# A change to a kernel

A Trainium2 kernel in raw Bass. Each change is traced through the code before it is run; then its result is given, and at the end why.

## The inputs

From the reference program:

~~~python
D_MODEL = 1024
BATCH = 1
SEQ = 1024
DEPTH = 2
GRID_W = 64
CTX_LEN = 256
Q_BLOCK = 128
ROPE_THETA = 10000.0
EPS = 1e-6
N_EVEN = (DEPTH + 1) // 2
N_ODD = DEPTH // 2
A_HEADS = 8
A_Q_LORA = 256
A_KV_LORA = 128
A_NOPE = 64
A_ROPE = 32
A_QK = A_NOPE + A_ROPE
A_V = 64
A_WIDTH = A_HEADS * A_V
B_HEADS = 4
B_D = 64
B_V = 2 * B_D
B_WIDTH = B_HEADS * B_V
E_SIZES = (A_Q_LORA, A_KV_LORA, A_ROPE, A_WIDTH,
           2 * B_HEADS * B_D, 2 * B_HEADS * B_D, B_WIDTH, B_WIDTH)
E_IN = sum(E_SIZES)
E_MIX = A_WIDTH + B_WIDTH
C_HEADS = 8
C_KV_HEADS = 2
C_HD = 128
C_WIDTH = C_HEADS * C_HD
O_SIZES = (C_WIDTH, C_KV_HEADS * C_HD, C_KV_HEADS * C_HD, C_WIDTH)
O_IN = sum(O_SIZES)
kernel_name = 'hybrid_mla_diff_gqa_prefix_trunk'
_drawn_inputs = setup_inputs
def setup_inputs(seed: int = 0) -> dict:
    key = jax.random.key(seed)
    ks = iter(jax.random.split(key, 40))
    def nrm(shape, scale):
        return jax.random.normal(next(ks), shape, jnp.float32) * scale
    def gain(shape):
        return 1.0 + nrm(shape, 0.05)
    D = D_MODEL
    NE, NO = N_EVEN, N_ODD
    inputs = {}
    inputs['x'] = nrm((BATCH, SEQ, D), 1.0)
    inputs['c'] = nrm((BATCH, D), 1.0)
    inputs['ctx'] = nrm((BATCH, CTX_LEN, D), 1.0)
    inputs['c_ctx'] = nrm((D,), 1.0)
    inputs['e_norm_g'] = gain((NE, D))
    inputs['e_w_mod'] = nrm((NE, D, 3 * D), 0.5 * D ** -0.5)
    inputs['e_b_mod'] = nrm((NE, 3 * D), 0.02)
    inputs['e_w_in'] = nrm((NE, D, E_IN), D ** -0.5)
    inputs['a_g_cq'] = gain((NE, A_Q_LORA))
    inputs['a_w_uq'] = nrm((NE, A_Q_LORA, A_HEADS * A_QK), A_Q_LORA ** -0.5)
    inputs['a_g_ckv'] = gain((NE, A_KV_LORA))
    inputs['a_w_ukv'] = nrm((NE, A_KV_LORA, A_HEADS * (A_NOPE + A_V)), A_KV_LORA ** -0.5)
    inputs['a_g_qn'] = gain((NE, A_QK))
    inputs['a_g_kn'] = gain((NE, A_QK))
    inputs['b_g_qn'] = gain((NE, B_D))
    inputs['b_g_kn'] = gain((NE, B_D))
    inputs['b_lam_q1'] = nrm((NE, B_D), 0.1)
    inputs['b_lam_k1'] = nrm((NE, B_D), 0.1)
    inputs['b_lam_q2'] = nrm((NE, B_D), 0.1)
    inputs['b_lam_k2'] = nrm((NE, B_D), 0.1)
    inputs['b_g_out'] = gain((NE, B_V))
    inputs['e_w_out'] = nrm((NE, E_MIX, D), E_MIX ** -0.5)
    inputs['o_norm_g'] = gain((NO, D))
    inputs['o_w_mod'] = nrm((NO, D, 3 * D), 0.5 * D ** -0.5)
    inputs['o_b_mod'] = nrm((NO, 3 * D), 0.02)
    inputs['o_w_in'] = nrm((NO, D, O_IN), D ** -0.5)
    inputs['c_g_qn'] = gain((NO, C_HD))
    inputs['c_g_kn'] = gain((NO, C_HD))
    inputs['o_w_out'] = nrm((NO, C_WIDTH, D), C_WIDTH ** -0.5)
    return inputs
def setup_inputs(seed=0):
    import zlib
    import numpy as np
    out = dict(_drawn_inputs(seed))
    spreads = {}
    factors = {'ctx': 4.675,
     'e_norm_g': 8.0,
     'e_b_mod': 4.424,
     'a_g_cq': 8.0,
     'a_w_uq': 5.027,
     'a_g_ckv': 8.0,
     'a_g_qn': 8.0,
     'a_g_kn': 8.0,
     'b_g_qn': 8.0,
     'b_g_kn': 8.0,
     'b_lam_q1': 8.0,
     'b_lam_q2': 8.0,
     'b_lam_k2': 8.0,
     'b_g_out': 8.0,
     'o_norm_g': 8.0,
     'o_b_mod': 8.0,
     'c_g_qn': 8.0,
     'c_g_kn': 8.0}
    for name, (base, spread) in spreads.items():
        noise = np.random.default_rng([zlib.crc32(name.encode()), seed]).standard_normal(out[name].shape)
        drawn = base * np.exp(spread * noise) if base else spread * noise
        out[name] = __import__('jax').numpy.asarray(drawn.astype(out[name].dtype))
    for name, factor in factors.items():
        out[name] = (out[name] * factor).astype(out[name].dtype)
    return out
~~~

## The kernel

This version passes the check below. Parts that the changes do not touch are left out, as marked.

~~~python
from contextlib import ExitStack
import numpy as np
import concourse.bass as bass
from concourse import mybir
F32 = mybir.dt.float32
F32R = mybir.dt.float32r
ALU = mybir.AluOpType
ACT = mybir.ActivationFunctionType
AX = mybir.AxisListType.X
P = 128
D = 1024
KD = D // P
CTX = 256
LAT = 1024
TOK = CTX + LAT
NT = TOK // P
NCT = CTX // P
GRID_W = 64
EPS = 1e-6
A_HEADS, A_NOPE, A_ROPE, A_V = 8, 64, 32, 64
A_QK = A_NOPE + A_ROPE
A_Q_LORA, A_KV_LORA = 256, 128
B_HEADS, B_D, B_V = 4, 64, 128
C_HEADS, C_KV, C_HD = 8, 2, 128
A_WIDTH, B_WIDTH = A_HEADS * A_V, B_HEADS * B_V
LAM_INIT = 0.2
# ... lines 27 to 34 left out
WR = 16
# ... lines 36 to 40 left out
class Chain:
    def __init__(self, nc, eng, sem):
        self.nc, self.eng, self.sem, self.n = nc, eng, sem, 0
    def link(self, ins):
        ins.then_inc(self.sem, 1)
        self.n += 1
        self.eng.wait_ge(self.sem, self.n)
def setup(nc, A, K, sem, PS):
    with ExitStack() as ctx:
        def sb(name, shape, dt=F32):
            return ctx.enter_context(nc.sbuf_tensor(name, shape, dt))
# ... lines 52 to 67 left out
        def _(sp):
# ... lines 69 to 72 left out
            for n, (q, k) in {"A": ("a_g_qn", "a_g_kn"), "B": ("b_g_qn", "b_g_kn"),
                              "C": ("c_g_qn", "c_g_kn")}.items():
                sp.dma_start(gain[n][:, 0, :], A[q][0, :].partition_broadcast(P)).then_inc(s_in, 16)
                sp.dma_start(gain[n][:, 1, :], A[k][0, :].partition_broadcast(P)).then_inc(s_in, 16)
                sp.dma_start(cs[n][:], A["rope" + n].rearrange("(t p) a f -> p t a f", p=P)).then_inc(s_in, 16)
            sp.dma_start(K["gcol"][:, 0:2], A["a_g_cq"][0, :].rearrange("(k p) -> p k", p=P),
                         allow_slow_non_contiguous=True).then_inc(s_in, 16)
            sp.dma_start(K["gcol"][:, 2:3], A["a_g_ckv"][0, :].rearrange("(k p) -> p k", p=P),
                         allow_slow_non_contiguous=True).then_inc(s_in, 16)
# ... lines 82 to 86 left out
        def _(pool):
            nc.gpsimd.memset(K["idn"][:], 0.0).then_inc(s_id, 1)
# ... lines 89 to 92 left out
        def _(act):
            act.wait_ge(s_cc, 32)
            nc.scalar.activation(ce[:], cc[:], ACT.Exp, scale=-1.0).then_inc(s_e, 1)
            act.wait_ge(s_v, 5)
            nc.scalar.activation(ls[:], ls[:], ACT.Exp).then_inc(s_le, 1)
        @block.tensor
        def _(pe):
            pe.wait_ge(s_id, 2)
            pe.wait_ge(s_c, 1)
            nc.tensor.transpose(PS[:, 0, 0:16], cc[:], K["idn"][0:16, 0:16]).then_inc(s_p, 1)
        @block.vector
        def _(dve):
            ch = Chain(nc, dve, s_v)
# ... lines 106 to 108 left out
            nc.vector.tensor_tensor(cc[:], cc[:], ce[:], ALU.mult).then_inc(s_c, 1)
# ... lines 110 to 129 left out
def plan_project(layer):
# ... lines 131 to 142 left out
    first = "c0" if layer == 0 else "kv"
# ... lines 144 to 150 left out
    if layer == 0:
        mod(0, (4, 5))
        chunks = ("bq", "bk")
        tiles = range(NT)
    else:
        chunks = ("q0", "q1")
        tiles = range(NCT, NT)
    prev = None
    for c in chunks:
        for t in tiles:
# ... lines 161 to 163 left out
            prev = (c, t)
# ... lines 165 to 174 left out
    prev = None
    for t in range(NT):
# ... lines 177 to 186 left out
        prev = t
    jobs += late + [("rowT", "uk", prev, 0), ("rowT", "uk", prev, 1)]
    return jobs
ITEMS = {"bq": (8, 64, 64, 0), "bk": (8, 64, 64, 1), "uq": (8, 96, 32, 0), "uk": (8, 96, 32, 1),
         "q0": (4, 128, 128, 0), "q1": (4, 128, 128, 0), "kv": (2, 128, 128, 1), "c0": (2, 0, 0, 0)}
TABLE = {"b": "tabB", "u": "tabA", "q": "tabC", "k": "tabC"}
def project(nc, A, K, sem, PS, layer):
    jobs = plan_project(layer)
    L = f"p{layer}_"
# ... lines 196 to 274 left out
    nxt = {"c0": ["bq"], "bq": ["bk"], "bk": ["bv"], "bv": ["ga"], "ga": ["u", "gb"]} if layer == 0 else \
# ... lines 276 to 285 left out
    with ExitStack() as ctx:
        def sb(name, shape, dt=F32):
            return ctx.enter_context(nc.sbuf_tensor(L + name, shape, dt))
        hh = sb("hT_hi", [P, KD, TOK], F32R)
        hl = sb("hT_lo", [P, KD, TOK], F32R)
        wh = sb("w_hi", [P, WR, 512], F32R)
        wl = sb("w_lo", [P, WR, 512], F32R)
        raw = sb("raw", [P, RAW, 512])
        X = sb("x_rows", [P, 2, 768])
        SQ = sb("squares", [P, 768])
        junk = sb("junk", [P, D], mybir.dt.bfloat16)
        Y = sb("y_rows", [P, 2, 768])
# ... lines 298 to 303 left out
        st = sb("stats", [P, 2, 4, 8])
        ssx = sb("x_stats", [P, 2, 4])
        if layer == 0:
            mrow = sb("mod_row", [2, 512])
            mb = sb("mod_bg", [2, 2, 512])
            with nc.sbuf_tensor(L + "x_tiles", [P, 2, D], F32) as xt:
# ... lines 310 to 316 left out
        else:
            xt = sb("x_tiles", [P, 2, D])
            tmpv = sb("modulated", [P, D])[:]
        S = {}
        def s(name):
            if name not in S:
                S[name] = sem(L + name)
            return S[name]
        block = ctx.enter_context(nc.Block())
        def free_wait(eng, i):
            if i >= 8:
# ... lines 328 to 330 left out
                eng.wait_ge(s(n), v)
# ... lines 332 to 352 left out
        for it in rope_items:
# ... lines 354 to 360 left out
        for it in rope_items:
# ... lines 362 to 384 left out
        def e_free(eng, e):
            if e >= 2:
                eng.wait_ge(s(f"e_st{e % 2}"), 32 * (e // 2))
        def g_free(eng, g):
            if g >= 2:
                eng.wait_ge(s(f"g_st{g % 2}"), 16 * (g // 2))
        def row_slot_free(eng, r):
            if r >= 2:
                c, t = items[r - 2]
                eng.wait_ge(s("y_ready"), r - 1)
                if c == "c0":
                    eng.wait_ge(s("job"), ordinal["rowT", "c0", t] + 1)
                    eng.wait_ge(s(f"kr_st{t % 2}"), 16 * (t // 2 + 1))
        def load_mod(act, j):
            _, l, jj = j
# ... lines 400 to 403 left out
            act.dma_start(mb[:, 0, :], bias[0, jj * 512:(jj + 1) * 512].partition_broadcast(2)).then_inc(s("mbg"), 16)
# ... lines 405 to 411 left out
        def load_c(act, t):
            if t == 0:
                for b in range(2):
                    act.wait_ge(s(f"g_st{b}"), 16 * (NT // 2))
                for b in range(2):
                    act.wait_ge(s(f"kr_st{b}"), 16 * NT // 2)
            if t >= 2:
                act.wait_ge(s("c_split"), t - 1)
                act.wait_ge(s("x_in"), x_in_value["row", "uk", t - 2, 1])
# ... lines 421 to 423 left out
        def x_stats(dve, ch, t):
# ... lines 425 to 429 left out
            nc.vector.reciprocal(ssx[:, b, 3:4], ssx[:, b, 2:3]).then_inc(s("xrs"), 1)
        def row_norm(dve, ch, c, t, r):
# ... lines 432 to 434 left out
            dve.wait_ge(s("x_in"), last_piece[c, t])
            if c == "c0":
# ... lines 437 to 439 left out
                nc.vector.tensor_scalar(st[:, b, 1, 1:2], st[:, b, 0, 1:2], 1.0 / A_KV_LORA, EPS, ALU.mult, ALU.add)\
                    .then_inc(s("var"), 1)
                dve.wait_ge(s("sd"), r + 1)
# ... lines 443 to 452 left out
            nc.vector.tensor_scalar(st[:, b, 1, 0:nh], st[:, b, 0, 0:nh], 1.0 / hd, EPS, ALU.mult, ALU.add)\
                .then_inc(s("var"), 1)
            dve.wait_ge(s("sd"), r + 1)
            ch.link(nc.vector.reciprocal(st[:, b, 3, 0:nh], st[:, b, 2, 0:nh]))
            ch.link(nc.vector.tensor_tensor(x3, x3, st[:, b, 3, 0:nh].unsqueeze(2).to_broadcast([P, nh, hd]), ALU.mult))
            dve.wait_ge(s(f"tab{b}"), 16 * tab_no[c, t])
            prev = y_user.get(r)
            if prev is not None:
                dve.wait_ge(s("job"), prev + 1)
# ... lines 462 to 465 left out
            if o:
                nc.vector.tensor_tensor(y3[:, :, 0:o], x3[:, :, 0:o],
                                        K["gnope"][:, qk, :].unsqueeze(1).to_broadcast([P, nh, o]), ALU.mult)
            nc.vector.tensor_tensor(u3, x3[:, :, o:], tv[:, 0, :].unsqueeze(1).to_broadcast([P, nh, rd]), ALU.mult)
            ch.link(nc.vector.tensor_tensor(v3, x3[:, :, o:], tv[:, 1, :].unsqueeze(1).to_broadcast([P, nh, rd]), ALU.mult))
            nc.vector.tensor_tensor(y3[:, :, o:o + h2], u3[:, :, 0:h2], v3[:, :, h2:rd], ALU.subtract)
            nc.vector.tensor_tensor(y3[:, :, o + h2:], u3[:, :, h2:rd], v3[:, :, 0:h2], ALU.add)\
                .then_inc(s("y_ready"), 1)
        @block.sync
        def _(sp):
            for i, r in enumerate(raws):
                if i >= RAW:
                    o = raws[i - RAW]
                    if o[0] == "w":
                        sp.wait_ge(s("w_split"), o[1] + 1)
                    elif o[2] < KD - 1:
                        sp.wait_ge(s("m_used"), m_no[o] + 1)
                    else:
                        sp.wait_ge(s("job"), ordinal[o[1]] + 1)
                if r[0] == "w":
                    src, n = pieces[r[1]]
                else:
                    _, (_, l, j), k = r
                    wm = A["e_w_mod"] if l == 0 else A["o_w_mod"]
                    src, n = wm[0, k * P:(k + 1) * P, j * 512:(j + 1) * 512], 512
                sp.dma_start(raw[:, i % RAW, 0:n], src).then_inc(s(raw_landed(r)[0]), 16)
        @block.gpsimd
        def _(pool):
            def split(p):
                name, v = raw_landed(("w", p))
                pool.wait_ge(s(name), v)
                if p >= WR:
# ... lines 498 to 504 stand in the diff
            for p in chunk_raws(chunk_order[0]):
                split(p[1])
            for i, j in enumerate(jobs):
                for p in split_at.get(j, ()):
                    split(p)
                if j in e_no:
                    e = e_no[j]
                    pool.wait_ge(s("e_done"), e + 1)
                    for src, name in ((eh, "h"), (el, "l")):
                        for dst, sap in store_of(j, src[:, e % 2, :], name):
                            pool.dma_start(dst, sap.bitcast(F32)).then_inc(s(f"e_st{e % 2}"), 16)
                if j in gs_no:
                    g = gs_no[j]
                    n, v = done_by[j]
                    pool.wait_ge(s(n), v)
                    if j[0] == "gate":
                        _, c, jj, a, n = j
# ... lines 522 to 535 left out
                if j[0] == "mod" and j[2] >= 4:
                    n, v = done_by[j]
                    pool.wait_ge(s(n), v)
                    pool.dma_start(A["grow"][j[1], :, (j[2] - 4) * 512:(j[2] - 3) * 512], mrow[:])\
# ... lines 540 to 543 left out
            if layer == 0:
                for b in range(2):
                    pool.wait_ge(s(f"kr_st{b}"), 16 * NT // 2)
                pool.wait_ge(s("grow_st"), 16 * 4)
        @block.scalar
        def _(act):
            def load_x(t):
                if t >= 2:
                    act.wait_ge(s("job"), ordinal["hT", t - 2, 1] + 1)
                src = (A["x0c"][t * P:(t + 1) * P, :] if t < NCT else A["x0l"][(t - NCT) * P:(t - NCT + 1) * P, :]) \
                    if layer == 0 else A["x1"][t * P:(t + 1) * P, :]
                act.dma_start(xt[:, t % 2, :], src).then_inc(s(f"xt{t % 2}"), 16)
            def norm_x(t):
                act.wait_ge(s(f"xt{t % 2}"), 16 * (t // 2 + 1))
                nc.scalar.activation(junk[:], xt[:, t % 2, :], ACT.Square, accum_out=ssx[:, t % 2, 0:1]).then_inc(s("xss"), 1)
                act.wait_ge(s("xvar"), t + 1)
                nc.scalar.activation(ssx[:, t % 2, 2:3], ssx[:, t % 2, 1:2], ACT.Sqrt).then_inc(s("xsd"), 1)
# ... lines 561 to 566 left out
            for j in jobs:
# ... lines 568 to 571 left out
                elif j[0] == "hT":
                    _, t, half = j
                    act.wait_ge(s("h_evac"), 2 * t + half + 1)
                    dst = hh[:, 4 * half:4 * half + 4, t * P:(t + 1) * P]
                    nc.scalar.activation(dst, tmpv[:, half * 512:(half + 1) * 512].rearrange("p (k n) -> p k n", k=4),
                                         ACT.Copy).then_inc(s("h_high"), 1)
# ... lines 578 to 581 left out
                elif j[0] == "row":
                    c, t = j[1], j[2]
                    r = item_no[c, t]
                    nh, hd, rd, _ = ITEMS[c]
# ... lines 586 to 592 left out
                    if c == "c0":
                        nc.scalar.activation(q[:, 0:384], bank[:, 0:384], ACT.Square)
                        nc.scalar.activation(x[:, 0:W0], bank[:, 0:W0], ACT.Copy).then_inc(s("x_in"), 1)
                    elif c == "uk":
# ... lines 597 to 603 left out
                        nc.scalar.activation(xk[:, :, A_NOPE:], krb, ACT.Copy).then_inc(s("x_in"), 1)
                        e = e_no[j]
                        e_free(act, e)
                        nc.scalar.activation(eh[:, e % 2, 0:256].rearrange("p (h n) -> p h n", h=4),
                                             kvv[:, :, A_NOPE:], ACT.Copy).then_inc(s("e_high"), 1)
                    else:
# ... lines 610 to 612 left out
                        nc.scalar.activation(x[:, o:o + n], bank[:, 0:n], ACT.Copy).then_inc(s("x_in"), 1)
# ... lines 614 to 618 left out
                    if x_in_value[j] == last_piece[c, t]:
                        act.wait_ge(s("var"), r + 1)
                        nc.scalar.activation(st[:, r % 2, 2, 0:nh], st[:, r % 2, 1, 0:nh], ACT.Sqrt)\
                            .then_inc(s("sd"), 1)
                elif j[0] in ("v", "rowT") and j in e_no:
# ... lines 624 to 627 left out
                    nc.scalar.activation(eh[0:rows, e % 2, 0:n], bank[0:rows, 0:n], ACT.Copy).then_inc(s("e_high"), 1)
                elif j[0] == "gate":
# ... lines 630 to 633 left out
                    nc.scalar.activation(gs[:, g % 2, 0:n], bank[:, 0:n], ACT.Copy).then_inc(s("gate_out"), 1)
                if layer == 0:
                    t = c_split_at.get(j)
                    if t is not None:
# ... lines 638 to 640 left out
                        nc.scalar.activation(chh[:], cl[:, t % 2, :], ACT.Copy).then_inc(s("c_high"), 1)
# ... lines 642 to 645 left out
        def _(dve):
            ch = Chain(nc, dve, s("chain"))
            x_stats(dve, ch, 0)
            for j in jobs:
                i = ordinal[j]
                bank = PS[:, i % 8, :]
                if j[0] == "mod":
                    _, l, jj = j
# ... lines 654 to 656 left out
                    if m:
                        prev = mods[m - 1]
                        if prev[2] < 4:
                            dve.wait_ge(s("job"), ordinal["modT", prev[1], prev[2]] + 1)
# ... lines 661 to 667 left out
                elif j[0] == "modT":
                    _, l, jj = j
# ... lines 670 to 672 left out
                elif j[0] == "hT":
                    _, t, half = j
                    side = 0 if t < NCT else 1
# ... lines 676 to 686 left out
                    if half == 1:
                        for b in range(2):
                            dve.wait_ge(s("h_high"), 2 * t + b + 1)
                            hs = (slice(None), slice(4 * b, 4 * b + 4), slice(t * P, (t + 1) * P))
                            nc.vector.tensor_tensor(hl[hs], tmpv[:, b * 512:(b + 1) * 512].rearrange("p (k n) -> p k n", k=4),
                                                    hh[hs].bitcast(F32), ALU.subtract).then_inc(s("h_low"), 1)
                        if t + 1 < NT:
                            x_stats(dve, ch, t + 1)
                elif j[0] == "row":
                    c, t = j[1], j[2]
                    r = item_no[c, t]
                    if j in e_no:
                        e = e_no[j]
                        dve.wait_ge(s("e_high"), e + 1)
                        if c == "uk":
                            src = bank.rearrange("p (h n) -> p h n", h=4)[:, :, A_NOPE:]
                            nc.vector.tensor_tensor(el[:, e % 2, 0:256].rearrange("p (h n) -> p h n", h=4), src,
                                                    eh[:, e % 2, 0:256].rearrange("p (h n) -> p h n", h=4).bitcast(F32),
                                                    ALU.subtract).then_inc(s("e_done"), 1)
# ... lines 706 to 719 left out
                elif j[0] in ("v", "rowT"):
# ... lines 721 to 723 left out
                    nc.vector.tensor_tensor(el[0:rows, e % 2, 0:n], bank[0:rows, 0:n],
                                            eh[0:rows, e % 2, 0:n].bitcast(F32), ALU.subtract).then_inc(s("e_done"), 1)
# ... lines 726 to 732 left out
        def _(pe):
            def landed(c, k):
                pe.wait_ge(s("w_split"), piece_of[c, k] + 1)
            for j in jobs:
# ... lines 737 to 755 left out
                elif kind == "hT":
                    _, t, half = j
# ... lines 758 to 762 left out
                elif kind == "rowT":
# ... lines 764 to 768 left out
                    src = X if c == "c0" else Y
                    for k in range(nb):
                        o = (4 * part + k) * w
                        last = nc.tensor.transpose(bank[0:w, k * P:(k + 1) * P], src[:, r % 2, o:o + w], K["idn"][:])
# ... lines 773 to 785 left out
                elif kind == "gate":
                    _, c, jj, a, n = j
# ... lines 788 to 808 left out
class Unit:
    def __init__(self, it, s, R, kv=None):
        self.it, self.s, self.R, self.kv = it, s, R, kv
    def value(self, a, c=0, per=1):
        return self.it * (a * self.R // per) + (a * (self.s // per) + c)
    def next(self, kv=None):
        return Unit(self.it, self.s + 1, self.R, kv)
    def wait(self, eng, sem, a, c=0, per=1):
        v = self.value(a, c, per)
        if not isinstance(v, int) or v > 0:
            eng.wait_ge(sem, v)
class Plan:
# ... lines 821 to 831 left out
        self.R = 2 if kind == "C" else 4
# ... lines 833 to 843 left out
    def parts(self, has_next):
# ... lines 845 to 865 left out
    def walk(self, eng):
        R, n = self.R, self.units // self.R
        if self.kind == "C":
            segs = [(0, 1, False), (1, 3, True), (3, 4, False), (4, 7, True), (7, 8, False)]
        elif n > 2:
            segs = [(0, 1, False), (1, n - 1, True), (n - 1, n, False)]
        else:
            segs = [(0, n, False)]
        def kv(it0, s):
            return (it0 * R + s) // (R * n // 2) if self.kind == "C" else (s // self.per_head) % self.KS
        for a, b, loop in segs:
            if loop:
                with eng.Fori(a, b) as it:
                    for s in range(R):
                        u = Unit(it, s, R, kv(a, s))
                        yield u, u.next(kv(a, s + 1) if self.kind != "C" else kv(a, s))
            else:
                for it in range(a, b):
                    for s in range(R):
                        u = Unit(it, s, R, kv(it, s))
                        yield u, None if it == n - 1 and s == R - 1 else u.next(kv(it, s + 1))
def attention(nc, A, K, sem, PS, kind, layer, ctx_queries):
    pl = Plan(kind, layer, ctx_queries)
    L = f"{kind}{int(ctx_queries)}_"
# ... lines 890 to 894 left out
    with ExitStack() as ctx:
        def sb(name, shape, dt=F32):
            return ctx.enter_context(nc.sbuf_tensor(L + name, shape, dt))
        S = {}
        def s(name):
            if name not in S:
                S[name] = sem(L + name)
            return S[name]
# ... lines 903 to 913 left out
        fc = sb("factor", [P, 2, maps, QT, NC])
# ... lines 915 to 932 left out
        def load_q(sp, u):
# ... lines 934 to 938 left out
            for half, dst in (("h", qh), ("l", ql)):
# ... lines 940 to 945 left out
                else:
                    for m in range(2):
                        for up in range(2):
                            src = A["qkB" + half][0, bass.ds(h, 1), m * B_D:(m + 1) * B_D, cs]
                            sp.dma_start(dst[up * B_D:(up + 1) * B_D, sl, m, :].bitcast(F32), src.rearrange("a p n -> (a p) n"))\
                                .then_inc(q_in, 16)
        def load_kv(sp, h, sl):
# ... lines 953 to 962 left out
            else:
# ... lines 964 to 966 left out
                else:
                    for m in range(2):
                        for up, half in enumerate("hl"):
                            src = A["qkB" + half][1, bass.ds(h, 1), m * B_D:(m + 1) * B_D, ks]
# ... lines 971 to 978 left out
        def wait_q(eng, u):
            eng.wait_ge(s(f"q_in{u.s % pl.QS}"), u.value(16 * n_qdma, 16 * n_qdma, pl.QS))
        def wait_kv(eng, u):
            if kind == "C":
                eng.wait_ge(s(f"kv_in{u.kv}"), kv_dmas)
            else:
                eng.wait_ge(s(f"kv_in{u.kv}"), u.value(kv_dmas, kv_dmas, pl.per_head * pl.KS))
        @block.sync
        def _(sp):
# ... lines 988 to 993 left out
            def store(u):
                u.wait(sp, s("o_out"), 1, 1)
                h = q_head(u)
                c0 = out_col0 + (0 if ctx_queries else 512 * (u.s % 2))
                dst = A[f"oT{layer}"].rearrange("(h n) t -> h n t", n=vrows)[bass.ds(h + out_row0 // vrows, 1), :, c0:c0 + QN]
                sp.dma_start(dst.rearrange("a n t -> (a n) t"), od[0:vrows, u.s % 2, :]).then_inc(s(f"o_st{u.s % 2}"), 16)
            def loads(u):
# ... lines 1001 to 1005 left out
                if kind != "C" and u.s % pl.per_head == 0:
                    h1 = u.value(1, pl.KS - 1, pl.per_head)
                    first = known and u.it == 0 and u.s == 0
# ... lines 1009 to 1021 left out
        def both(eng, step):
            first = Unit(0, 0, pl.R, 0)
# ... lines 1024 to 1031 left out
        def _(pe):
            def step(u, nxt, part):
                what, i = part
                if what == "S":
                    m, jj = divmod(i, nch)
                    pieces, _ = pl.chunks[jj]
                    if i == 0:
                        wait_q(pe, nxt)
                        wait_kv(pe, nxt)
                    nxt.wait(pe, s("exped"), C, i - 1)
# ... lines 1042 to 1065 left out
                        last = nc.tensor.transpose(bank[:, q * P:(q + 1) * P], probs_of(u, 0, q, i * P, P), K["idn"][:])
# ... lines 1067 to 1090 left out
        def _(act):
            def step(u, nxt, part):
                what, i = part
                if what == "E":
                    m, jj = divmod(i, nch)
                    pieces, c = pl.chunks[jj]
                    if i == 0:
                        nxt.wait(act, s("turned"), KT, -KT)
                    nxt.wait(act, s("maxed"), C, i + 1)
                    b = nxt.s % 2
                    for q, k0, n, view in chunk_views(sc[(nxt.s * C + i) % 2], pieces):
                        last = nc.scalar.activation(probs_of(nxt, m, q, k0, n), view, ACT.Exp,
                                                    bias=nm[:, b, m, q, c:c + 1], accum_out=rs[:, b, m, q, c:c + 1])
                    last.then_inc(s("exped"), 1)
                elif what == "T":
# ... lines 1106 to 1108 left out
                    nc.scalar.activation(th[:, r, :], tbank[i % 2][:, 0:QN], ACT.Copy).then_inc(s("high"), 1)
                elif what == "STAT" and NC > 1:
                    nxt.wait(act, s("diff"), 1, 1)
                    b = nxt.s % 2
                    f = fc[:, b].rearrange("p m q c -> p (m q c)")
                    nc.scalar.activation(f, f, ACT.Exp).then_inc(s("diff_exp"), 1)
                elif what == "OUT":
                    b = u.s % 2
                    u.wait(act, s("multiplied"), KT, KT)
                    if packed:
                        u.wait(act, s("o_out"), 1, 0)
                        nc.scalar.activation(low[:], obank[b][A_V:P, 0:QN], ACT.Copy).then_inc(s("o_low"), 1)
                    else:
                        u.wait(act, s(f"o_st{b}"), 16, 0, 2)
                        nc.scalar.activation(od[:, b, :], obank[b][:, 0:QN], ACT.Copy).then_inc(s("o_out"), 1)
            both(act, step)
        @block.gpsimd
        def _(pool):
            def step(u, nxt, part):
                what, i = part
                if what == "N":
                    c = min(i // 4, NC - 1)
                    if maps == 1 and i < pl.dve_segs:
                        return
                    if i == (0 if maps == 2 else pl.dve_segs):
                        u.wait(pool, s("factors"), 1, 1)
# ... lines 1135 to 1141 stand in the diff
        def _(dve):
            per = (4 if NC > 1 else 0) + (maps - 1)
            def step(u, nxt, part):
                what, i = part
                if what == "M":
                    m, jj = divmod(i, nch)
                    pieces, c = pl.chunks[jj]
                    nxt.wait(dve, s("scored"), C, i + 1)
                    n = pieces[0][2]
                    view = sc[(nxt.s * C + i) % 2][:, 0:n * len(pieces)].rearrange("p (q n) -> p q n", n=n)
                    q0 = pieces[0][0]
                    nc.vector.tensor_reduce(nm[:, nxt.s % 2, m, q0:q0 + len(pieces), c], view, AX, ALU.max,
                                            negate=True).then_inc(s("maxed"), 1)
                elif what == "T":
                    u.wait(dve, s("high"), KT, i + 1)
                    r = (u.s * KT + i) % ring
                    nc.vector.tensor_tensor(tl[:, r, :], tbank[i % 2][:, 0:QN], th[:, r, :].bitcast(F32),
                                            ALU.subtract).then_inc(s("split"), 1)
                elif what == "N":
# ... lines 1161 to 1167 left out
                    for q in range(QT):
                        v = probs_of(u, 0, q, 256 * i, 256)
                        if maps == 2:
                            last = nc.vector.scalar_tensor_tensor(v, probs_of(u, 1, q, 256 * i, 256),
                                                                  fc[:, u.s % 2, 1, q, c:c + 1], v, ALU.mult, ALU.add)
                        else:
                            last = nc.vector.tensor_scalar(v, v, fc[:, u.s % 2, 0, q, c:c + 1], None, ALU.mult)
                    last.then_inc(s("norm_dve"), 1)
                elif what == "STAT":
                    b = nxt.s % 2
                    k = [0]
                    def link(ins):
                        k[0] += 1
                        ins.then_inc(s("chain"), 1)
                        nxt.wait(dve, s("chain"), per, k[0])
                    nxt.wait(dve, s("exped"), C, C)
                    flat = [t[:, b].rearrange("p m q c -> p (m q) c") for t in (nm, rs, fc)]
                    mq = maps * QT
                    if NC > 1:
                        link(nc.vector.tensor_reduce(gn[:], flat[0], AX, ALU.min))
                        nc.vector.tensor_tensor(flat[2], gn[:].unsqueeze(2).to_broadcast([P, mq, NC]), flat[0],
                                                ALU.subtract).then_inc(s("diff"), 1)
                        nxt.wait(dve, s("diff_exp"), 1, 1)
                        link(nc.vector.tensor_tensor(flat[1], flat[1], flat[2], ALU.mult))
                        link(nc.vector.tensor_reduce(den[:], flat[1], AX, ALU.add))
                        link(nc.vector.reciprocal(den[:], den[:]))
                        last = nc.vector.tensor_tensor(flat[2], flat[2], den[:].unsqueeze(2).to_broadcast([P, mq, NC]),
                                                       ALU.mult)
                    else:
                        last = nc.vector.reciprocal(flat[2], flat[1])
                    if maps == 2:
                        link(last)
                        f1 = fc[:, b, 1].rearrange("p q c -> p (q c)")
                        last = nc.vector.tensor_scalar(f1, f1, K["neglam"][:], None, ALU.mult)
                    last.then_inc(s("factors"), 1)
                    assert k[0] == per, (k, per)
                elif what == "OUT" and packed:
                    b = u.s % 2
                    u.wait(dve, s("o_low"), 1, 1)
                    u.wait(dve, s(f"o_st{b}"), 16, 0, 2)
                    nc.vector.tensor_tensor(od[0:A_V, b, :], obank[b][0:A_V, 0:QN], low[:], ALU.add)\
                        .then_inc(s("o_out"), 1)
            both(dve, step)
# ... lines 1211 to 1219 stand in the diff
        S = {}
        def s(name):
            if name not in S:
                S[name] = sem(L + name)
            return S[name]
        wh = sb("w_hi", [P, KD, D], F32R)
        wl = sb("w_lo", [P, KD, D], F32R)
# ... lines 1227 to 1272 stand in the diff
                    else:
# ... lines 1274 to 1391 stand in the diff
        A[name] = nc.dram_tensor(name, shape, dt, kind="Internal").ap()
    for half in "hl":
        scratch("qkA" + half, (2 * A_HEADS, A_QK, TOK))
        scratch("vA" + half, (TOK, A_WIDTH))
        scratch("qkB" + half, (2, B_HEADS, P, TOK))
        scratch("vB" + half, (TOK, B_WIDTH))
        scratch("qC" + half, (C_HEADS, C_HD, LAT))
        scratch("kC" + half, (C_KV, C_HD, TOK))
        scratch("vC" + half, (TOK, C_KV * C_HD))
    scratch("tabA", (TOK, 2, 2, A_ROPE), F32)
    scratch("tabB", (TOK, 2, 2, B_D), F32)
    scratch("tabC", (TOK, 2, 2, C_HD), F32)
    scratch("cT", (3, P, TOK), F32)
    scratch("krow", (TOK, A_ROPE), F32)
    scratch("gateT0", (D, TOK), F32)
    scratch("gateT1", (D, LAT), F32)
    scratch("oT0", (D, TOK), F32)
    scratch("oT1", (D, LAT), F32)
    scratch("x1", (TOK, D), F32)
    scratch("grow", (2, 2, D), F32)
    A["x0c"], A["x0l"] = A["ctx"][0], A["x"][0]
    with ExitStack() as ctx:
# ... lines 1414 to 1417 left out
        K = {n: ctx.enter_context(nc.sbuf_tensor("k_" + n, shape, F32)) for n, shape in
             {"idn": [P, P], "cT": [P, 16], "neglam": [P, 1], "gcol": [P, 3], "gnope": [P, 2, A_NOPE],
              "modc": [P, 2, 2, KD, 2]}.items()}
        PS = ctx.enter_context(nc.psum_tensor("psum", [P, 8, 512], F32))
        steps = [
            lambda: setup(nc, A, K, sem, PS),
            lambda: project(nc, A, K, sem, PS, 0),
            lambda: attention(nc, A, K, sem, PS, "B", 0, False),
            lambda: attention(nc, A, K, sem, PS, "B", 0, True),
            lambda: attention(nc, A, K, sem, PS, "A", 0, False),
            lambda: attention(nc, A, K, sem, PS, "A", 0, True),
            lambda: out_project(nc, A, K, sem, PS, 0, A["x1"]),
            lambda: project(nc, A, K, sem, PS, 1),
            lambda: attention(nc, A, K, sem, PS, "C", 1, False),
            lambda: out_project(nc, A, K, sem, PS, 1, out),
# ... lines 1433 to 1453 left out
    arrays, A = {}, {}
# ... lines 1455 to 1465 left out
~~~

## The check

Each version is built for the chip and then run in the instruction-level simulator with its race detector on. The run must end, and the outputs must be finite and agree with the reference within bounds. A version can fail by a data race, a semaphore race, a deadlock, NaN or inf, wrong values, a read of memory that it has not written, or a refusal by the build. The simulator fills memory that was never written with NaN and refuses most reads of bytes that still belong to an earlier tile.

## Change 1, to the kernel above

~~~diff
--- before.py
+++ after.py
@@ -498,7 +498,8 @@
                     pool.wait_ge(s("job"), ordinal[pos[chunk_of[p - WR]][-1]] + 1)
                 n = pieces[p][1]
                 src = raw[:, raw_no["w", p] % RAW, 0:n]
-                nc.gpsimd.tensor_copy(wh[:, p % WR, 0:n], src).then_inc(s("w_high"), 1)
+                nc.gpsimd.tensor_scalar(wh[:, p % WR, 0:n], src, 1.0, 1.0, ALU.mult, ALU.mult)\
+                    .then_inc(s("w_high"), 1)
                 pool.wait_ge(s("w_high"), p + 1)
                 nc.gpsimd.tensor_tensor(wl[:, p % WR, 0:n], src, wh[:, p % WR, 0:n].bitcast(F32),
                                         ALU.subtract).then_inc(s("w_split"), 1)
@@ -1135,7 +1136,7 @@
                         pool.sem_inc(s("pool_went_on"), 1)
                     for q in range(QT):
                         v = probs_of(u, 0, q, 256 * i, 256)
-                        last = nc.gpsimd.tensor_scalar(v, v, fc[:, u.s % 2, 0, q, c:c + 1], None, ALU.mult)
+                        last = nc.gpsimd.tensor_scalar(v, v, fc[:, u.s % 2, 0, q, c:c + 1], 1.0, ALU.mult, ALU.mult)
                     last.then_inc(s("norm_pool"), 1)
             both(pool, step)
         @block.vector
@@ -1211,9 +1212,10 @@
 def out_project(nc, A, K, sem, PS, layer, out):
     L = f"o{layer}_"
     tiles = NT if layer == 0 else NT - NCT
-    t0 = 0 if layer == 0 else NCT
     R = 2
+    n_out = tiles * P
     w_out = A["e_w_out"] if layer == 0 else A["o_w_out"]
+    KB = A_WIDTH // P
     with ExitStack() as ctx:
         def sb(name, shape, dt=F32):
             return ctx.enter_context(nc.sbuf_tensor(L + name, shape, dt))
@@ -1227,46 +1229,53 @@
         raw = sb("raw", [P, 4, D])
         o = sb("o", [P, 2, KD, P])
         g = sb("g", [P, 2, KD, P])
-        ge = sb("g_exp", [P, KD * P])
-        sq = sb("o_sq", [P, 512])
-        nrm = sb("o_norm", [P, 512])
+        y = sb("y", [P, KD, P])
         yh = sb("y_hi", [P, 2, KD, P], F32R)
         yl = sb("y_lo", [P, 2, KD, P], F32R)
         xt = sb("x", [P, 2, D])
         res = sb("res", [P, 2, D])
         gb = sb("gate_rows", [P, 2, D])
-        ones = sb("ones", [P, P])
-        gout = sb("b_gain", [P, 1])
+        if layer == 0:
+            ob = sb("o_b", [P, n_out])
+            sq = sb("o_sq", [P, n_out])
+            ones = sb("ones", [P, P])
+            var = sb("b_var", [P, NT, B_HEADS])
+            rstd = sb("b_rstd", [P, NT, B_HEADS])
+            diag = sb("b_diag", [P, B_HEADS, P])
+            gout = sb("b_gain", [P, 1])
+            VAR = PS[:, 5, 0:NT * B_HEADS].rearrange("p (t h) -> p t h", h=B_HEADS)
         block = ctx.enter_context(nc.Block())
-        def segs(eng):
+        def walk(eng):
             n = tiles // R
-            if layer == 0:
-                parts = [(0, 1, False), (1, n, True)]
-            else:
-                parts = [(0, 1, False), (1, n, True)]
-            for a, b, loop in parts:
+            for a, b, loop in [(0, 2, False), (2, n - 1, True), (n - 1, n, False)] if layer == 0 else \
+                    [(0, 1, False), (1, n - 1, True), (n - 1, n, False)]:
                 if loop:
                     with eng.Fori(a, b) as it:
                         for q in range(R):
-                            yield Unit(it, q, R)
+                            yield Unit(it, q, R), Unit(it, q - 1, R), Unit(it, q + 1, R)
                 else:
                     for it in range(a, b):
                         for q in range(R):
-                            yield Unit(it, q, R)
+                            yield (Unit(it, q, R), Unit(it, q - 1, R) if it or q else None,
+                                   Unit(it, q + 1, R) if it < n - 1 or q < R - 1 else None)
+        last_tiles = [Unit(tiles // R - 1, q, R) for q in range(R)]
         def side(u):
-            return 0 if layer == 0 and isinstance(u.it, int) else 1
+            return 0 if layer == 0 and isinstance(u.it, int) and u.it * R + u.s < NCT else 1
         @block.sync
         def _(sp):
+            def store(u):
+                u.wait(sp, s("added"), 1, 1)
+                sp.dma_start(out[bass.ds(u.value(P, 0), P), :], res[:, u.s % 2]).then_inc(s(f"st{u.s % 2}"), 16)
             def load(u):
-                b = u.s
+                b = u.s % 2
                 tok = u.value(P, 0)
-                if not (isinstance(u.it, int) and u.it == 0):
-                    u.wait(sp, s("y_made"), 1, -1)
-                    u.wait(sp, s("added"), 1, -1)
+                u.wait(sp, s("y_made"), 1, -1)
                 sp.dma_start(o[:, b], A[f"oT{layer}"].rearrange("(k p) t -> p k t", p=P)[:, :, bass.ds(tok, P)])\
                     .then_inc(s(f"in{b}"), 16)
                 sp.dma_start(g[:, b], A[f"gateT{layer}"].rearrange("(k p) t -> p k t", p=P)[:, :, bass.ds(tok, P)])\
                     .then_inc(s(f"in{b}"), 16)
+                if not (isinstance(u.it, int) and u.it == 0):
+                    store(Unit(u.it, u.s - 2, R))
                 if layer == 0:
                     if side(u) == 0:
                         src = A["x0c"][u.s * P:(u.s + 1) * P, :]
@@ -1274,118 +1283,156 @@
                         src = A["x0l"][bass.ds(u.value(P, -CTX), P), :]
                 else:
                     src = A["x1"][bass.ds(u.value(P, CTX), P), :]
-                sp.dma_start(xt[:, b], src).then_inc(s(f"in{b}"), 16)
-            first = True
+                sp.dma_start(xt[:, b], src).then_inc(s(f"x_in{b}"), 16)
+            if layer == 0:
+                for h in range(B_HEADS):
+                    if h:
+                        sp.wait_ge(s("squared"), h)
+                    sp.dma_start(ob[:], A["oT0"][A_WIDTH + h * P:A_WIDTH + (h + 1) * P, :]).then_inc(s("b_in"), 16)
             for k in range(KD):
                 if k >= 4:
                     sp.wait_ge(s("w_split"), k - 3)
                 sp.dma_start(raw[:, k % 4, :], w_out[0, k * P:(k + 1) * P, :]).then_inc(s(f"raw{k % 4}"), 16)
-                if k == 0:
-                    for side_ in range(2):
-                        sp.dma_start(gb[:, side_], A["grow"][layer, side_, :].partition_broadcast(P)).then_inc(s("small"), 16)
-                    if layer == 0:
-                        sp.dma_start(gout[:], A["b_g_out"][0, :].rearrange("(p a) -> p a", a=1),
-                                     allow_slow_non_contiguous=True).then_inc(s("small"), 16)
+                if k == 0 and layer == 0:
+                    sp.dma_start(gout[:], A["b_g_out"][0, :].rearrange("(p a) -> p a", a=1),
+                                 allow_slow_non_contiguous=True).then_inc(s("b_gain"), 16)
                 if k in (1, 2):
                     load(Unit(0, k - 1, R))
-            for u in segs(sp):
+                if k == 3:
+                    for side_ in range(2):
+                        sp.dma_start(gb[:, side_], A["grow"][layer, side_, :].partition_broadcast(P))\
+                            .then_inc(s("gate_in"), 16)
+            for u, _, _ in walk(sp):
                 if not (isinstance(u.it, int) and u.it == 0):
                     load(u)
+            for u in last_tiles:
+                store(u)
             for b in range(2):
                 sp.wait_ge(s(f"st{b}"), 16 * (tiles // 2))
         @block.gpsimd
         def _(pool):
-            nc.gpsimd.memset(ones[:], 1.0).then_inc(s("ones"), 1)
-            for u in segs(pool):
-                b = u.s
+            def add(u):
+                b = u.s % 2
                 u.wait(pool, s("gated"), 1, 1)
                 nc.gpsimd.tensor_tensor(res[:, b], res[:, b], xt[:, b], ALU.add).then_inc(s("added"), 1)
-                u.wait(pool, s("added"), 1, 1)
-                pool.dma_start(out[bass.ds(u.value(P, 0), P), :], res[:, b]).then_inc(s(f"st{b}"), 16)
+            if layer == 0:
+                nc.gpsimd.memset(ones[:], 1.0).then_inc(s("ones"), 1)
+            for u, prev, _ in walk(pool):
+                if prev is not None:
+                    add(prev)
+            add(last_tiles[-1])
         @block.scalar
         def _(act):
-            for k in range(KD):
+            if layer == 0:
+                for h in range(B_HEADS):
+                    act.wait_ge(s("b_in"), 16 * (h + 1))
+                    if h:
+                        act.wait_ge(s("sq_sum"), h)
+                    nc.scalar.activation(sq[:], ob[:], ACT.Square).then_inc(s("squared"), 1)
+                act.wait_ge(s("var"), 1)
+                nc.scalar.activation(var[:], var[:], ACT.Sqrt).then_inc(s("sd"), 1)
+            def high_w(k):
                 act.wait_ge(s(f"raw{k % 4}"), 16 * (k // 4 + 1))
                 nc.scalar.activation(wh[:, k, :], raw[:, k % 4, :], ACT.Copy).then_inc(s("w_high"), 1)
-            for u in segs(act):
-                b = u.s
-                act.wait_ge(s(f"in{b}"), u.value(48, 48, 2))
-                u.wait(act, s("g_made"), 1, 0)
-                nc.scalar.activation(ge[:], g[:, b].rearrange("p k n -> p (k n)"), ACT.Exp, scale=-1.0)\
-                    .then_inc(s("g_exp"), 1)
-                if layer == 0:
-                    u.wait(act, s("sq_sum"), 1, 0)
-                    nc.scalar.activation(sq[:], o[:, b, 4:8].rearrange("p k n -> p (k n)"), ACT.Square)\
-                        .then_inc(s("squared"), 1)
-                    u.wait(act, s("var"), 1, 1)
-                    nc.scalar.activation(nrm[:], nrm[:], ACT.Sqrt).then_inc(s("sd"), 1)
+            for k in range(4):
+                high_w(k)
+            for u, prev, _ in walk(act):
+                b = u.s % 2
+                u.wait(act, s(f"in{b}"), 32, 32, 2)
+                nc.scalar.activation(g[:, b], g[:, b], ACT.Silu).then_inc(s("g_made"), 1)
                 u.wait(act, s("y_raw"), 1, 1)
                 u.wait(act, s("projected"), 1, -1)
-                nc.scalar.activation(yh[:, b], o[:, b], ACT.Copy).then_inc(s("y_high"), 1)
+                nc.scalar.activation(yh[:, b], y[:], ACT.Copy).then_inc(s("y_high"), 1)
+                if prev is None:
+                    for k in range(4, KD):
+                        high_w(k)
         @block.vector
         def _(dve):
-            for k in range(KD):
+            def low_w(k):
                 dve.wait_ge(s("w_high"), k + 1)
                 nc.vector.tensor_tensor(wl[:, k, :], raw[:, k % 4, :], wh[:, k, :].bitcast(F32), ALU.subtract)\
                     .then_inc(s("w_split"), 1)
-            per = 2 + (3 if layer == 0 else 0)
-            def finish(u, last_links):
-                b = u.s
+            def make_diag(u):
+                if layer == 0:
+                    u.wait(dve, s("spread"), 1, 0)
+                    nc.vector.tensor_tensor(diag[:], K["idn"][:].unsqueeze(1).to_broadcast([P, B_HEADS, P]),
+                                            rstd[:, bass.ds(u.value(1, 0), 1), :].rearrange("p a h -> p (a h)")
+                                            .unsqueeze(2).to_broadcast([P, B_HEADS, P]), ALU.mult)\
+                        .then_inc(s("diag"), 1)
+            def finish(u):
+                b = u.s % 2
                 u.wait(dve, s("projected"), 1, 1)
                 u.wait(dve, s(f"st{b}"), 16, 0, 2)
-                sd = side(u)
-                for n in range(2):
-                    last = nc.vector.tensor_tensor(res[:, b, n * 512:(n + 1) * 512], PS[:, 2 * b + n, :],
-                                                   gb[:, sd, n * 512:(n + 1) * 512], ALU.mult)
-                last.then_inc(s("gated"), 1)
-            dve.wait_ge(s("small"), 48 if layer == 0 else 32)
-            for u in segs(dve):
-                b = u.s
-                k = [0]
-                def link(ins):
-                    k[0] += 1
-                    ins.then_inc(s("chain"), 1)
-                    u.wait(dve, s("chain"), per, k[0])
-                u.wait(dve, s("g_exp"), 1, 1)
-                link(nc.vector.tensor_scalar_add(ge[:], ge[:], 1.0))
-                link(nc.vector.reciprocal(ge[:], ge[:]))
-                gv = g[:, b].rearrange("p k n -> p (k n)")
-                nc.vector.tensor_tensor(gv, gv, ge[:], ALU.mult).then_inc(s("g_made"), 1)
-                ov = o[:, b].rearrange("p k n -> p (k n)")
+                nc.vector.tensor_tensor(res[:, b], PS[:, 2 * b:2 * b + 2, :].rearrange("p a n -> p (a n)"),
+                                        gb[:, side(u)], ALU.mult).then_inc(s("gated"), 1)
+            if layer == 0:
+                ch = Chain(nc, dve, s("chain"))
+                dve.wait_ge(s("sq_sum"), B_HEADS)
+                nc.vector.tensor_scalar(var[:], VAR, 1.0 / B_V, EPS, ALU.mult, ALU.add).then_inc(s("var"), 1)
+                dve.wait_ge(s("sd"), 1)
+                ch.link(nc.vector.reciprocal(rstd[:], var[:]))
+                dve.wait_ge(s("b_gain"), 16)
+                ch.link(nc.vector.tensor_scalar_mul(gout[:], gout[:], 1.0 - LAM_INIT))
+            for k in range(4):
+                low_w(k)
+            make_diag(Unit(0, 0, R))
+            for u, prev, nxt in walk(dve):
+                b = u.s % 2
+                ov, yv, gv = o[:, b], y[:], g[:, b]
+                u.wait(dve, s("g_made"), 1, 1)
+                u.wait(dve, s("y_made"), 1, 0)
                 if layer == 0:
-                    u.wait(dve, s("sq_sum"), 1, 1)
-                    nc.vector.tensor_scalar(nrm[:], PS[:, 4, :], 1.0 / B_V, EPS, ALU.mult, ALU.add).then_inc(s("var"), 1)
-                    u.wait(dve, s("sd"), 1, 1)
-                    link(nc.vector.reciprocal(nrm[:], nrm[:]))
-                    link(nc.vector.tensor_tensor(ov[:, 512:], ov[:, 512:], nrm[:], ALU.mult))
-                    link(nc.vector.tensor_scalar(ov[:, 512:], ov[:, 512:], gout[:], 1.0 - LAM_INIT, ALU.mult, ALU.mult))
-                u.wait(dve, s("g_made"), 1, 1)
-                nc.vector.tensor_tensor(ov, ov, gv, ALU.mult).then_inc(s("y_raw"), 1)
-                assert k[0] == per
+                    nc.vector.tensor_tensor(yv[:, 0:KB], ov[:, 0:KB], gv[:, 0:KB], ALU.mult)
+                    nc.vector.scalar_tensor_tensor(gv[:, KB:], ov[:, KB:], gout[:], gv[:, KB:], ALU.mult, ALU.mult)\
+                        .then_inc(s("b_gated"), 1)
+                    u.wait(dve, s("b_gated"), 1, 1)
+                    u.wait(dve, s("spread"), 1, 1)
+                    nc.vector.tensor_tensor(yv[:, KB:], gv[:, KB:], PS[:, 4, :].rearrange("p (h n) -> p h n", h=B_HEADS),
+                                            ALU.mult).then_inc(s("y_raw"), 1)
+                else:
+                    nc.vector.tensor_tensor(yv, ov, gv, ALU.mult).then_inc(s("y_raw"), 1)
                 u.wait(dve, s("y_high"), 1, 1)
-                nc.vector.tensor_tensor(yl[:, b].rearrange("p k n -> p (k n)"), ov,
-                                        yh[:, b].rearrange("p k n -> p (k n)").bitcast(F32), ALU.subtract)\
-                    .then_inc(s("y_made"), 1)
-                finish(u, None)
+                nc.vector.tensor_tensor(yl[:, b], yv, yh[:, b].bitcast(F32), ALU.subtract).then_inc(s("y_made"), 1)
+                if nxt is not None:
+                    make_diag(nxt)
+                if prev is None:
+                    for k in range(4, KD):
+                        low_w(k)
+                    dve.wait_ge(s("gate_in"), 32)
+                else:
+                    finish(prev)
+            finish(last_tiles[-1])
         @block.tensor
         def _(pe):
-            pe.wait_ge(s("ones"), 1)
-            def sums(u):
+            def spread(u):
                 if layer == 0:
-                    u.wait(pe, s("squared"), 1, 1)
-                    u.wait(pe, s("var"), 1, 0)
-                    nc.tensor.matmul(PS[:, 4, :], ones[:], sq[:], start=True, stop=True).then_inc(s("sq_sum"), 1)
-            pe.wait_ge(s("w_split"), KD)
-            for u in segs(pe):
-                b = u.s
-                sums(u)
+                    u.wait(pe, s("diag"), 1, 1)
+                    u.wait(pe, s("y_raw"), 1, 0)
+                    nc.tensor.matmul(PS[:, 4, :], ones[:], diag[:].rearrange("p h n -> p (h n)"),
+                                     start=True, stop=True).then_inc(s("spread"), 1)
+            if layer == 0:
+                pe.wait_ge(s("ones"), 1)
+                for h in range(B_HEADS):
+                    pe.wait_ge(s("squared"), h + 1)
+                    for t in range(NT):
+                        last = nc.tensor.matmul(VAR[:, t, h:h + 1], sq[:, t * P:(t + 1) * P], ones[:, 0:1],
+                                                start=h == 0 and t == 0, stop=h == B_HEADS - 1 and t == NT - 1,
+                                                skip_group_check=True)
+                    last.then_inc(s("sq_sum"), 1)
+            spread(Unit(0, 0, R))
+            for u, prev, nxt in walk(pe):
+                b = u.s % 2
                 u.wait(pe, s("y_made"), 1, 1)
                 u.wait(pe, s("gated"), 1, -1)
                 for n in range(2):
                     for k in range(KD):
+                        if prev is None and n == 0:
+                            pe.wait_ge(s("w_split"), k + 1)
                         last = three_passes(nc, PS[:, 2 * b + n, :], (yh[:, b, k, :], yl[:, b, k, :]),
                                             (wh[:, k, n * 512:(n + 1) * 512], wl[:, k, n * 512:(n + 1) * 512]),
                                             k == 0, k == KD - 1)
+                    if n == 0 and nxt is not None:
+                        spread(nxt)
                 last.then_inc(s("projected"), 1)
 def trunk(nc, A, out, debug=None):
     def scratch(name, shape, dt=F32):
~~~

### Trace

1. Hunks in order.
- Weight split on Pool: `tensor_copy` into `wh` becomes `tensor_scalar` by 1.0 twice.
- Attention "N" on Pool: the second scalar becomes 1.0 with `ALU.mult`.
- `out_project` header: `t0` goes, `n_out` and `KB` arrive.
- Buffers: `ge`, `nrm` go; `y`, `ob`, `sq` [P,1280], `var`, `rstd`, `diag` arrive; `VAR` is bank 5.
- `walk` replaces `segs` and yields neighbours; `side` changes.
- sync: `store` moves here from Pool; `xt` loads now increment `x_in{b}`; `in{b}` counts two loads; new `b_in`, `b_gain`, `gate_in`.
- Pool: `add`, and in layer 0 the memset of `ones`. scalar: squares per head, `Silu`, split weights. vector: `make_diag`, delayed `finish`. tensor: `VAR` sums, `spread` into bank 4.

2. Pool scalars. `src, 1.0, 1.0, ALU.mult, ALU.mult` gives src times one, written to the same F32R tile; `w_high` keeps its one increment. The second site multiplies by `fc` [P,1] and then by 1.0. All operands are in SBUF, so Pool can reach them. Values do not change.

3. Unit arithmetic. `value` is `it*(a*R//per) + a*(s//per) + c`. For `Unit(1,-1)`, a=1: 2-1=1, tile 1; slot `-1 % 2` = 1. For `Unit(it,2)`: 2it+2, slot 0. Layer 0 has n=5: it 0,1 unrolled, 2,3 looped, 4 unrolled. Layer 1 has n=4: 0, loop 1,2, then 3. `side`: tiles 0 and 1 give 0; looped registers start at tile 4, side 1. In `finish(prev)` at it=1, s=0, prev is tile 1, 1 < 2, side 0. The indices are right.

4. Per-head squares. Sync loads head 0 into `ob`, then waits `squared` >= h before head h. The head rows are 512+128h, width 1280, matching `ob`. ScalarE waits `b_in` 16(h+1) and, from h=1, `sq_sum` >= h before overwriting `sq`. PE waits `squared` >= h+1, reads ten 128-column slices, and increments `sq_sum` on the last matmul. Could a later `b_in` load fill an earlier count? Load h is issued only after `squared` h, which follows count 16h. No.

5. `VAR` accumulation. Forty [128,1] outputs share bank 5. Only h=0,t=0 has start. The Trainium skill's page "PSUM — Partial Sum Buffer" says such a start clears the bits over the whole bank in the written quadrants, and a matmul without it overwrites where the bit is clear. M=128 covers all four quadrants and each column is written once, so each later column overwrites stale data. DVE reads after `sq_sum` >= 4; nothing else touches bank 5 afterwards. Contraction is over the 128 feature rows, so partition = token, as `diag` needs.

6. Variance and diag. DVE writes `var`, ScalarE waits `var` 1 and takes Sqrt, DVE waits `sd` 1, reciprocal into `rstd` is linked. `gout` waits `b_gain` 16 and is linked. `diag` tile t multiplies `idn` by `rstd[:, t, :]`; ones.T @ diag puts rstd of token n, head h, at column h*128+n on every partition. That is the needed factor. `make_diag(u)` waits `spread` >= u before reuse; `spread(u)` waits `diag` >= u+1 and `y_raw` >= u, so bank 4 is overwritten only after tile u-1 has read it.

7. Start-up deadlock? PE tile 0 waits `y_made` 1; its n=0 pass needs `w_split` 8. DVE after `y_made` 1 does `make_diag(1)`, whose wait `spread` >= 1 is met by the initial spread, then `low_w(4..7)`. ScalarE issues `high_w(4..7)` after `y_high` 1. Sync's raw k=4 waits `w_split` >= 1, done in the first four. `gate_in` is issued at k=3. PE then meets `diag` 2 and `y_raw` 1. The cycle question closes.

8. Middle trip, tile 4 (it=2, s=0). Sync waits `y_made` >= 3, so `o` and `g` slot 0 from tile 2 are finished. It issues both `in0` loads, then `store` of tile 2 waits `added` >= 3, then reloads `xt` slot 0. The add of tile 2 has read `xt`, so overwriting is safe. ScalarE waits `in0` at 2*32+32=96, three pairs. DVE `finish(4)` waits `st0` >= 32, the stores of tiles 0 and 2. `res` reuse is ordered. PE waits `gated` >= 3, freeing banks 0 and 1.

9. Who tells the reader of `xt` that its load has landed? The load is `sp.dma_start(xt[:, b], src).then_inc(s(f"x_in{b}"), 16)`. The reader is Pool: `u.wait(pool, s("gated"), 1, 1)` and then `nc.gpsimd.tensor_tensor(res[:, b], res[:, b], xt[:, b], ALU.add)`. In the removed code the load raised `in{b}`, and ScalarE's wait for 48 covered it through the whole chain. Now ScalarE waits 32 per tile for `o` and `g` only. A search of all five new engine bodies for `x_in` in `out_project` finds the increment and no wait.

10. Is there an indirect order? For tile 0 the add follows `gated` 1, hence `projected` 1 and `gate_in` 32. The gate loads are issued after the x load on the same queue, but the page "DMA: Bandwidth & Descriptors" says completion is not FIFO per issuing engine and only a DMA's own full count shows its data landed. So `gate_in` or a later `in{b}` proves nothing.

11. Last trip, layer 0, tile 9, to test even a FIFO view. Sync: waits `y_made` >= 8, issues `in1` loads, waits `added` >= 8, issues store of tile 7, then the x load of tile 9. After that come only store(8) and store(9), the latter waiting `added` 10. `finish(9)` waits `projected` 10 and `st1` >= 64, that is stores of tiles 1,3,5,7, all issued before this x load. So no waited DMA follows the x load at all before add(9). The write of `xt[:, 1]` and Pool's read are unordered on every schedule. Layer 1 tile 7 is the same.

12. Remaining places. DVE's two-bank PSUM read `PS[:, 2*b:2*b+2, :]` is wide but permitted by the advanced-details note on multiple banks, and PE is in the other pair or bank 4. `yv[:, 0:KB]` carries no increment, but a later DVE instruction raises `y_raw`, on a strict FIFO engine. `b_gated` closes the in-place `gv` read. `Silu` is a listed function; its accuracy cannot be judged here. SBUF growth is about 5 KiB each for `ob` and `sq`, with `y` 4 KiB and `diag` 2 KiB, against removed `ge`, old `sq`, `nrm`; large tiles `wh`, `wl` 32 KiB each, `raw` 16, `o`,`g`,`yh`,`yl`,`xt`,`res`,`gb` 8 each bring it near 155 KiB, below 208.

13. Weighing. Indices, PSUM use and the new chains hold. The one fault is the residual load: `x_in0` and `x_in1` are raised but never awaited, so Pool reads `xt` with nothing ordering it after the DMA write. In practice the data may land early and values could be right, yet the race detector looks for order. For the first tiles the same gap could touch unwritten bytes, but the unordered pair is certain. The forecast is a data race on `xt` in `out_project`.

Verdict before the run: it fails with a data race (chance of passing: 4 in 100).

### Result

The version failed with a data race.

~~~text
RaceCondition: Single-core race (core 0)
READ(o0_x) without proper synchronization with prior op WRITE(o0_x) that updates o0_x_in1 to 80, but this READ only waited on o0_x_in1 >= 64 since its last clear or decrement (424 increments before that are not counted). The prior op is SDMA packets on HWDGE queue of SP (qSPDynamicHW) engines 0,1,2,3,4,5,6,7,8,9,10,11,12,13,14,15 (#514 on engine 0).
Prior Instruction I-13556 :  SP DMACopy out=[dt.float32@o0_x_set+1024:[[2048, 128], [1, 1024]]] in=[dt.float32@in_x_set+917504:[[1024, 128], [1, 1024]]] queue=qSPDynamicHW mode=Copy oob_is_err=True cce_op=AluOpType.bypass single_packet=False ant_dge_precooked=True  update:S[o0_x_in1]+=16
Current Instruction I-13592 :  PL TensorTensor wait:S[o0_gated]>=10 out=[dt.float32@o0_res_set+1024:[[2048, 128], [1, 1024]]] in=[dt.float32@o0_res_set+1024:[[2048, 128], [1, 1024]], dt.float32@o0_x_set+1024:[[2048, 128], [1, 1024]]] op=AluOpType.add  update:S[o0_added]++1
~~~

## Trying a fix

Steps 9 to 11 found this fault. The WRITE is the fifth load of `xt` slot 1, tile 9, raising `o0_x_in1` to 80. The READ is Pool's last add in `out_project`, I-13592: its printed wait is `gated` 10, and the message credits it with only 64.

~~~diff
--- before.py
+++ after.py
@@ -1315,4 +1315,5 @@
                 b = u.s % 2
                 u.wait(pool, s("gated"), 1, 1)
+                u.wait(pool, s(f"x_in{b}"), 16, 16, 2)
                 nc.gpsimd.tensor_tensor(res[:, b], res[:, b], xt[:, b], ALU.add).then_inc(s("added"), 1)
             if layer == 0:
~~~

The count is 16 per load of a slot: `Unit(it, 0)` waits 16it+16, `Unit(it, -1)` waits 16it, and tile 9 waits 80. The next load of a slot follows `added`, so no later increment can fill an earlier count. Every awaited load is issued without needing that tile's add, so no cycle arises. Layer 1 uses the same line. What remains is a value error or a race in layer 1 that this stop may have hidden. Chance of passing: 90 in 100.

The patched version passed the check.

The pass confirms that the missing wait was the reported fault, and that no race, deadlock or wrong value hid behind it in either layer; the patched version was not run on a chip. The patch cures the fault: Pool now waits for the load it reads. The split of the residual load from `in{b}` and the moved stores stay. Both layers share the line, so no second place is left. The first two hunks were not tested alone.

## Why change 1 failed

The write of a DMA issued from sync, like this load, is ordered before a reader only through a wait that covers its completion; a count on a separate semaphore covers nothing until somebody waits for it. The rule is on the Trainium skill's page "DMA: Bandwidth & Descriptors". Before the change the residual load also raised `in{b}`, and `u.value(48, 48, 2)` on ScalarE covered it, with Pool's add at the end of the chain.

The credit of 64 needs a closer reading than step 10 gives. The same page calls the semaphore increment a strongly ordered write, which lands only after every earlier write from that SDMA engine. A later load of the same queue whose full count is awaited, and which uses the same 16 engines, therefore covers an earlier residual load. For tile 8 the `in1` loads of tile 9 do this. The last load has no such successor before its add, so on a chip too Pool may add stale residual rows there.

The trace in hindsight. The forecast before the first run was right. Steps 9 and 11 decided it and hold: step 9 found the increment of `x_in` and no wait, and step 11 named the pair that was reported, tile 9 in slot 1. Step 10 goes too far with "proves nothing": completion is not FIFO per issuing engine, but an awaited later DMA of the same queue over the same engines does cover an earlier write. Step 11 tested that view as well, which is why the verdict did not rest on step 10. Step 13 repeats the slip where it says that the gap could touch unwritten bytes for the first tiles: the residual loads of tiles 0 and 1 are issued before the gate loads, which run over the same 16 engines and which DVE awaits with `gate_in` 32 before the first `finish`. The patched version passes with the bank 4 and bank 5 sums and the start-up order unchanged, which bears out steps 5 to 7 for the simulator. Layer 1's tile 7 has the same gap by the code; the first run stopped before it, and the patched version passes there.

To carry over. When a change moves one load off a shared semaphore onto its own and lowers the shared count, find the wait that now covers that load before its read, in the reading engine or in an engine whose work the reader waits for. Test the last load separately, since there may be no later awaited DMA behind it.
